# A change to a kernel

A Trainium2 kernel in raw Bass. Each change is traced through the code before it is run; then its result is given, and at the end why.

## The inputs

From the reference program:

~~~python
D_MODEL = 1024
BATCH = 1
SEQ = 256
DEPTH = 2
D_FF = 2816
FFN_HALF = 0.5
DN_HEAD_DIM = 128
DN_HEADS = D_MODEL // 128
DN_WIDTH = DN_HEADS * DN_HEAD_DIM
DN_CONV = 4
DN_CHUNK = 64
SB_HEAD_DIM = 128
SB_HEADS = D_MODEL // 128
SB_WIDTH = SB_HEADS * SB_HEAD_DIM
SB_BLOCK = 128
IN_SIZES = (3 * DN_WIDTH, DN_WIDTH, DN_HEADS, DN_HEADS, SB_WIDTH, SB_WIDTH, SB_WIDTH, D_MODEL, D_MODEL)
N_IN = 4 * DN_WIDTH + 2 * DN_HEADS + 3 * SB_WIDTH + 2 * D_MODEL
RMS_EPS = 1e-6
L2_EPS = 1e-6
GRID_W = 64
Q_BLOCK = 128
ROPE_THETA = 10000.0
EPS = 1e-6
MLA_HEADS = 6
MLA_NOPE = 64
MLA_ROPE = 32
MLA_V = 64
MLA_Q_RANK = 256
MLA_KV_RANK = 128
GQA_HEADS = 6
GQA_KV_HEADS = 2
GQA_DIM = 64
GMLP_GROUPS = 4
GMLP_DIM = 64
GMLP_CHUNK = 128
W_A = MLA_HEADS * MLA_V
W_B = GQA_HEADS * GQA_DIM
W_C = GMLP_GROUPS * GMLP_DIM
D_MIX = W_A + W_B + W_C
IN_SPLITS = (MLA_Q_RANK, MLA_KV_RANK, MLA_ROPE, W_B, GQA_KV_HEADS * GQA_DIM, GQA_KV_HEADS * GQA_DIM, 2 * W_C)
D_IN = 1568
MEM_HEADS = 4
def setup_inputs(seed=0):
    out = dict(first_inputs(seed))
    for name, value in second_inputs(seed + 1).items():
        if name != "x":
            out[name + "_2"] = value
    return out
def setup_inputs(seed=0):
    import zlib
    import numpy as np
    out = dict(_drawn_inputs(seed))
    spreads = {}
    factors = {'mla_q_norm_2': 3.368,
     'gqa_q_norm_2': 4.169,
     'gqa_k_norm_2': 4.681,
     'gmlp_v_norm_2': 3.744,
     'gmlp_b_s_2': 4.189,
     'mem_x_norm_2': 8.0,
     'mem_kv_norm_2': 8.0,
     'ffn_conv_b_2': 8.0}
    for name, (base, spread) in spreads.items():
        noise = np.random.default_rng([zlib.crc32(name.encode()), seed]).standard_normal(out[name].shape)
        drawn = base * np.exp(spread * noise) if base else spread * noise
        out[name] = __import__('jax').numpy.asarray(drawn.astype(out[name].dtype))
    for name, factor in factors.items():
        out[name] = (out[name] * factor).astype(out[name].dtype)
    return out
~~~

## The kernel

This version passes the check below. Parts that the changes do not touch are left out, as marked.

~~~python
from contextlib import ExitStack
from itertools import chain
import numpy as np
import concourse.bass as bass
from concourse import mybir
F32 = mybir.dt.float32
F32R = mybir.dt.float32r
ALU = mybir.AluOpType
ACT = mybir.ActivationFunctionType
AX_X = mybir.AxisListType.X
P = 128
D = 1024
S = 256
ST = S // P
KB = D // P
# ... lines 16 to 18 left out
DEPTH = 2
RING = 3
UNIT = 2048
# ... lines 22 to 36 left out
MLA_DK, NOPE, ROPE = 96, 64, 32
MIX2_UNITS = 9 + 4 + 4 + 2 + 2
LAYER2_TURNS = (MIX2_UNITS + FFN_UNITS) // RING
V2_MIX, V2_CQ, V2_CKV, V2_GQ, V2_GK, V2_ON, V2_MEMX, V2_MEMKV, V2_FFN, V2_CB, V2_BS = 0, 8, 10, 11, 12, 13, 21, 29, 37, 45, 89
# ... lines 41 to 53 left out
def constants():
# ... lines 55 to 73 left out
    before = (j < i).astype(np.float32)
# ... lines 75 to 87 left out
    by_token = lambda v: v.T.reshape(ST, P, ROPE).transpose(1, 0, 2).reshape(P, ST * ROPE)
# ... lines 89 to 116 left out
DELTA_PE = Steps(["turned"] + sum([[f"p{i}"] + (["eg"] if i == 2 else []) + [f"q{i}"] for i in range(LEVELS)], [])
                 + ["uw", "kv0", "ws1", "o", "osum"])
DELTA_ACT = Steps(["blocks", "uw", "query", "osq", "ors"])
DELTA_DVE = Steps(sum([[f"p{i}", f"y{i}"] + ([f"x{i}"] if i + 1 < LEVELS else []) for i in range(LEVELS)], [])
                  + ["qdec", "s0", "v1", "osq"])
PRE_ACT = Steps(["sq", "rs"])
SB_PE = Steps(["z", "tri", "pv"])
SB_ACT = Steps(["soft", "w", "o"])
SB_DVE = Steps(["nsp", "ex", "o"])
ROWS_ACT = Steps(["ln", "eg", "high"])
ROWS_DVE = Steps(["y", "g", "beg", "low", "cols"])
ROW_LOW = 32
def scores_order(n):
    return ["s0", "s1", "t0", "v0"] + sum([[f"t{i}"] + ([f"s{i + 1}"] if i + 1 < n else []) + [f"v{i}"] for i in range(1, n)], [])
# ... lines 131 to 139 left out
ME_BATCHES = 2
ME_ORDER = [f"{kind}{b}" for kind in "stv" for b in range(ME_BATCHES)]
ME_PE = Steps(ME_ORDER)
ME_ACT = Steps([f"{kind}{b}" for kind in ("e", "pt", "oh") for b in range(ME_BATCHES)])
# ... lines 144 to 150 stand in the diff
FIRST_SILU, SECOND_SILU = 7, 1
UNSCALED_AT = 4
PIECE_ORDER = [(n, t) for n in range(2) for t in range(ST)]
def pair_units(c):
# ... lines 155 to 165 left out
PARTS = 4
# ... lines 167 to 171 left out
def plan(units, weights):
    parts = [(u, i) for u in units for i in range(PARTS)]
    ends = [round(len(parts) * sum(weights[:i + 1]) / sum(weights)) for i in range(len(weights))]
    return [parts[a:b] for a, b in zip([0] + ends, ends)]
numbers = lambda units: [MIX1_ORDER.index(u) for u in units]
DELTA_PLAN = sum((plan(numbers(units), (DELTA_WEIGHT if at else FRONT_WEIGHT + DELTA_WEIGHT)) for at, units in enumerate(DELTA_BG)), [])
# ... lines 178 to 185 stand in the diff
    n = 128 if kind in "ba" or (kind, int(c)) == ("gb", 3) else 256
    start = {"q": 0, "k": D, "v": 2 * D, "z": 3 * D, "b": B_COL, "a": A_COL, "sq": SB_COL, "sk": SB_COL + D,
             "sv": SB_COL + 2 * D, "ga": GA_COL, "gb": GB_COL, "wa": 0, "wb": 0, "wo": 0}[kind]
    return kind, c, start + int(256 * c), n
# ... lines 190 to 195 left out
def build_program(nc, a, const, out):
    ctx = ExitStack()
    with ctx:
        def sb(name, shape, dt=F32):
            return ctx.enter_context(nc.sbuf_tensor("sb_" + name, shape, dt))
        def sem(name):
            return ctx.enter_context(nc.semaphore(name))
        ps = ctx.enter_context(nc.psum_tensor("ps", [P, 8, 512], F32))
# ... lines 204 to 206 left out
        x = sb("x", [P, ST, D])
        hT_both = sb("hT", [P, 2, KB, S], F32R)
        hT_h, hT_l = (hT_both[:, i] for i in range(2))
        o_h = sb("o_h", [P, KB, S], F32R)
# ... lines 211 to 216 stand in the diff
        sq = sb("sq", [P, 2, 512])
        rs = sb("rs", [P, 2, 512])
        decay, attn, yinv = (sb(n, [P, 512]) for n in ("decay", "attn", "yinv"))
        quad = sb("quad", [P, 4, 512])
# ... lines 221 to 244 left out
        sqf = sq[:].rearrange("p a n -> p (a n)")
        rsf = rs[:].rearrange("p a n -> p (a n)")
        act_parts, last_act = ([o[:, i:i + 2, :].rearrange("p a n -> p (a n)") for o in (o_h, o_l)] for i in (0, 2))
# ... lines 248 to 250 left out
        junk = kT[:].rearrange("p (t k) n -> p t (k n)", t=ST)
        memx = quad[:].rearrange("p (t k) n -> p t (k n)", t=ST)
        mem_k = quad[:, 0:2, :].rearrange("p a (k n) -> p (a k) n", n=S)
        mem_v = quad[:, 2:4, :]
# ... lines 255 to 283 left out
        hi_ready, lo_ready, unit_done = sem("hi_ready"), sem("lo_ready"), sem("unit_done")
# ... lines 285 to 303 left out
        me_pe, me_act, me_dve = sem("me_pe"), sem("me_act"), sem("me_dve")
        mem_loaded, mem_rstd, mem_kv = sem("mem_loaded"), sem("mem_rstd"), sem("mem_kv")
# ... lines 306 to 322 left out
        def _(sp):
            def load(b, k, src, kk, n):
                slot = k % RING
                sp.wait_ge(lo_ready, RING * b + (k + 1))
                sp.sem_inc(loads_begun, 1)
                dst = raw[:, slot, 0:kk * n].rearrange("p (k n) -> p k n", k=kk)
                sp.dma_start(dst, src).then_inc(raw_loaded[slot], 16)
            def load_heads(b, k, src):
# ... lines 331 to 335 left out
                for h in range(2):
                    for j in range(3):
                        done = heads_loaded[k % 2] if h + j else raw_loaded[slot]
                        sp.dma_start(dst[:, :, j, h, :], src[:, :, h, j, :]).then_inc(done, 16)
            def load_pieces(b, k, l):
# ... lines 341 to 345 left out
                sp.dma_start(dst[:, :, 0:n0], cols("w_in_2", l, c0, n0)).then_inc(raw_loaded[slot], 16)
                sp.dma_start(dst[:, :, n0:n0 + n1], cols("w_in_2", l, c1, n1)).then_inc(pieces_loaded, 16)
            def cols(w, l, c0, n):
                return of_layer(w, l)[:, :, bass.ds(c0, n)].rearrange("o (k p) n -> p (o k) n", p=P)
# ... lines 350 to 370 left out
            for l in range(DEPTH):
                b = LAYER1_TURNS * l
                ffn("ffn1_w_in", "ffn1_w_out", l, b, rest_of_constants if l == 0 else None)
                for r in range(MIX1_UNITS):
                    kind, _, c0, n = mix1_unit(r)
                    w = {"wa": "w_branch_a", "wb": "w_branch_b", "wo": "w_out"}.get(kind, "w_in")
                    load(b + NCH, r, cols(w, l, c0, n), 8, n)
                ffn("ffn2_w_in", "ffn2_w_out", l, b + (FFN_UNITS + MIX1_UNITS) // RING, next_vectors if l + 1 < DEPTH else None)
            with sp.Fori(0, DEPTH) as l:
# ... lines 380 to 387 left out
                for at, name, n in ((V2_MIX, "mix_norm_2", 8), (V2_CQ, "mla_q_norm_2", 2), (V2_CKV, "mla_kv_norm_2", 1),
                                    (V2_ON, "out_norm_2", 8), (V2_MEMX, "mem_x_norm_2", 8), (V2_MEMKV, "mem_kv_norm_2", 8),
# ... lines 390 to 400 left out
                for r in range(len(W2_COLS)):
# ... lines 402 to 404 left out
                    c0, n = W2_COLS[r]
                    if r in (2, 3):
                        load_heads(b, r, of_layer("w_in_2", l)[:, 512 * (r - 2):512 * (r - 1), c0:c0 + n])
                    else:
# ... lines 409 to 420 stand in the diff
            sp.wait_ge(x_ready, updates(6 * DEPTH - 1))
            sp.dma_start(gain_row, a["final_norm_2"].partition_broadcast(P)).then_inc(start_loaded, 16)
            for t, c in ((0, slice(0, D)), (1, slice(D // 2, D))):
                sp.wait_ge(out_ready, t + 1)
# ... lines 425 to 427 left out
        def _(pool):
            pool.sem_inc(lo_ready, RING)
            for u, width in enumerate(WIDTHS):
# ... lines 431 to 442 left out
        def _(pe):
# ... lines 444 to 446 left out
            def weights(k, kk, n):
                slot = k % RING
                return [w[:, slot, 0:kk * n].rearrange("p (k n) -> p k n", k=kk) for w in (hi, lo)]
            def arrived(b, k):
                pe.wait_ge(lo_ready, RING * b + (k + RING + 1))
            def high_arrived(b, k):
                pe.wait_ge(hi_ready, RING * b + (k + 1))
# ... lines 454 to 460 left out
            def feature_major(b, k, src, bank, q=None):
                arrived(b, k)
                wh, wl = weights(k, KB, 256)
                for i in range(2):
                    for c in range(KB):
                        if q is not None and i == 0 and c % 2 == 0:
                            pe.wait_ge(h_ready, 4 * q + (c // 2 + 1))
                        ins = product(ps[:, bank, i * S:(i + 1) * S],
                                      [((wh[:, c, i * P:(i + 1) * P], wl[:, c, i * P:(i + 1) * P]), (src[0][:, c, :], src[1][:, c, :]))],
                                      c == 0, c == KB - 1)
                return ins
            def token_major(b, k, src, dst, n=256, kk=8, c0=0, w=256):
                arrived(b, k)
                wh, wl = weights(k, kk, n)
                for t in range(ST):
                    tt = slice(t * P, (t + 1) * P)
                    ins = product(dst(t), [((src[0][:, c, tt], src[1][:, c, tt]), (wh[:, c, c0:c0 + w], wl[:, c, c0:c0 + w])) for c in range(kk)])
                return ins
            def wide(b, k, bank):
                high_arrived(b, k)
                wh, wl = weights(k, KB, 256)
                for i in range(2):
                    for c in range(KB):
                        mm(ps[:, bank + i, :].rearrange("p (h n) -> p h n", h=2), wh[:, c, i * P:(i + 1) * P], hT_both[:, :, c, :],
                           start=c == 0, stop=False, skip_group_check=True)
                arrived(b, k)
                for i in range(2):
                    for c in range(KB):
                        ins = mm(ps[:, bank + i, 0:S], wl[:, c, i * P:(i + 1) * P], hT_h[:, c, :],
                                 start=False, stop=c == KB - 1, skip_group_check=True)
                return ins
            hT, oT = (hT_h, hT_l), (o_h, o_l)
            def warm(bank):
                for _ in range(WARM):
                    nc.tensor.transpose(ps[:, bank, 0:P], ident, ident)
            def turn(g, bank):
                for i in range(2):
                    for t in range(ST):
# ... lines 499 to 513 stand in the diff
                    ins.then_inc(unit_done, 1)
            def unscaled_part(b, k, bank, q, k0, k1):
                if k0 == 0:
                    arrived(b, k)
                w = weights(k, KB, 256)
                for t in range(ST):
                    tt_ = slice(t * P, (t + 1) * P)
                    for c in range(k0, k1):
                        if t == 0 and c % 2 == 0:
                            pe.wait_ge(h_ready, 4 * q + (c // 2 + 1))
                        for n, (o, wt) in enumerate(((o_h, w[0]), (o_l, w[0]), (o_h, w[1]))):
                            ins = mm(ps[:, bank, t * S:(t + 1) * S], o[:, (c + UNSCALED_AT) % KB, tt_], wt[:, c, :],
                                     start=(t, c, n) == (0, 0, 0), stop=(c, n) == (KB - 1, 2), skip_group_check=True)
                if k1 == KB:
                    ins.then_inc(unit_done, 1)
            def turn_row(e, bank):
# ... lines 530 to 536 stand in the diff
                if early < 4:
                    pe.wait_ge(x_ready, updates(n))
                    for g in range(early, 4):
                        turn(g, banks[g])
                    feature_part(b, u1, bank1, q, 0, split_at, True, src)
                    turn_row(e, row_bank)
                    feature_part(b, u0, bank0, q, split_at, KB, True, src)
                    feature_part(b, u1, bank1, q, split_at, KB, True, src)
                else:
                    turn_row(e, row_bank)
                    feature_part(b, u1, bank1, q, 0, KB, True, src)
            def ffn(f, b, gate_read, G0, next_n=None, last_up=None, vectors=None):
# ... lines 549 to 551 left out
                def down(bb, k, first, last):
                    arrived(bb, k)
                    wh, wl = weights(k, 2, D)
                    act_h, act_l = last_act if last else act_parts
                    for at, (n, t) in enumerate(PIECE_ORDER):
# ... lines 557 to 561 left out
                        for i in range(2):
                            c = slice(i * S + t * P, i * S + (t + 1) * P)
                            e = slice(n * 512, (n + 1) * 512)
                            pairs.append(((act_h[:, c], act_l[:, c]), (wh[:, i, e], wl[:, i, e])))
# ... lines 566 to 571 left out
                feature_major(b, 3, hT, SECOND_UP).then_inc(unit_done, 1)
                pe.wait_ge(act_ready, F0 + 2)
                down(b, 4, True, False)
                def turn_of(j, last_up=None):
# ... lines 576 to 580 left out
                    else:
                        feature_major(b + j, 3, hT, last_up).then_inc(unit_done, 1)
# ... lines 583 to 595 left out
            def quarters(b, r, src, bank, n=256, by_token=False, q=None):
                wh, wl = weights(r, KB, n)
                work = []
                for w, acts in ((wh, src), (wl, src[0:1])):
                    for i in range(ST if by_token else n // P):
                        blk = slice(i * P, (i + 1) * P)
                        for k in range(KB):
                            for act in acts:
                                pair = (act[:, k, blk], w[:, k, :]) if by_token else (w[:, k, blk], act[:, k, :])
                                work.append((ps[:, bank, i * S:(i + 1) * S], pair, k, w is wl))
                high_arrived(b, r)
                low = False
                for part in range(PARTS):
                    for at in range(len(work) * part // PARTS, len(work) * (part + 1) // PARTS):
                        dst, (left, right), k, of_low = work[at]
                        if of_low and not low:
                            arrived(b, r)
                            low = True
                        if q is not None and k % 2 == 0:
                            pe.wait_ge(h_ready, 4 * q + (k // 2 + 1))
                        ins = mm(dst, left, right, start=at == 0, stop=of_low and k == KB - 1, skip_group_check=True)
                    if part == PARTS - 1:
                        ins.then_inc(unit_done, 1)
                    yield
            def unit1_parts(l, b, r):
                kind, c, _, n = mix1_unit(r)
# ... lines 622 to 649 left out
            def delta(l):
# ... lines 651 to 686 left out
                pe.wait_ge(rows_dve, ROWS_DVE.at(l, "cols"))
# ... lines 688 to 692 left out
                for c in range(NPAIR):
                    g = NPAIR * l + c
                    wa = lambda name: pe.wait_ge(dl_act, DELTA_ACT.at(g, name))
                    wv = lambda name: pe.wait_ge(dl_dve, DELTA_DVE.at(g, name))
# ... lines 697 to 772 left out
            def stick(l, c):
                g = NPAIR * l + c
                wa = lambda name: pe.wait_ge(sb_act, SB_ACT.at(g, name))
                wv = lambda name: pe.wait_ge(sb_dve, SB_DVE.at(g, name))
# ... lines 777 to 812 left out
            def mixer1(l, b, q):
# ... lines 814 to 823 left out
                wh, wl = weights(2, KB, 256)
# ... lines 825 to 873 left out
            def weights_out(pbuf, bank):
                for i in range(2):
                    for kt in range(ST):
                        for t in range(ST):
                            ins = nc.tensor.transpose(ps[:, bank + i, kt * S + t * P:kt * S + (t + 1) * P],
                                                      pbuf[:, (i * ST + t) * S + kt * P:(i * ST + t) * S + (kt + 1) * P], ident)
                return ins
            def mixer2(l, b, q):
                wa = lambda name: pe.wait_ge(m2_act, M2_ACT.at(l, name))
                wv = lambda name: pe.wait_ge(m2_dve, M2_DVE.at(l, name))
# ... lines 884 to 923 left out
                gmlp = lambda u: token_major(b, u, hT, lambda t: ps[:, u + 1, t * S:(t + 1) * S]).then_inc(unit_done, 1)
# ... lines 925 to 927 left out
                mm(ps[:, 0, 0:S], cc("ones"), kT[:, 0, :], start=True, stop=False)
                mm(ps[:, 0, 0:S], cc("ones"), kT[:, 1, :], start=False, stop=True)
                mm(ps[:, 0, S:2 * S], cc("ones"), kT[:, 2, :], start=True, stop=True)
                mm(ps[:, 2, :], cc("halves"), flat(kT[:, 3:5, :]), start=True, stop=True)
                mm(ps[:, 3, :], cc("halves"), flat(kT[:, 5:7, :]), start=True, stop=True).then_inc(m2_pe, 1)
# ... lines 933 to 935 left out
                wv("kr")
# ... lines 937 to 940 left out
                wv("gn")
# ... lines 942 to 944 left out
                wv("cn")
                arrived(b, 7)
                w = weights(7, 2, 576)
# ... lines 948 to 952 left out
                wv("kpe")
                arrived(b, 8)
                w = weights(8, 1, 768)
# ... lines 956 to 959 left out
                for j in range(3):
                    ins = mm(ps[0:96, QB[j], :], cc("rot")[0:96, 0:96], flat(kT[0:96, 2 * j:2 * j + 2, :]), start=True, stop=True)
                    if j:
                        ins.then_inc(m2_pe, 1)
                wv("gr")
                for t in range(ST):
                    tt_ = slice(t * P, (t + 1) * P)
                    vals = tuple(v[:, 0, :].rearrange("p (h e) -> p h e", h=MLA_H)[:, :, NOPE:P] for v in w)
# ... lines 968 to 970 left out
                def turn_out(i):
                    for j in range(2):
                        k = (2 * i + j + OUT_AT) % KB
                        for t in range(ST):
# ... lines 975 to 985 stand in the diff
                                    pe.wait_ge(h_ready, 4 * (q + 2) + (p // 2 + 1))
                                k = (p + OUT_AT) % KB
                                for act in acts:
                                    ins = mm(ps[:, 4 + m, t * S:(t + 1) * S], act[:, k, t * P:(t + 1) * P], w[:, k, :],
                                             start=(p, t) == (0, 0) and w is wh and act is hT_h, stop=p == KB - 1 and w is wl, skip_group_check=True)
                            if between is not None and w is wh and t == 0:
                                between()
                    return ins
                def attention():
                    yield
                    for step in scores_order(M2_BATCHES):
                        kind, beta = step[0], int(step[1:])
                        bank = 2 * (beta % 2)
                        if kind == "s":
                            if beta == 0:
                                wa("kv")
                            wv(("qr", "qr1")[beta] if beta < 2 else f"o{beta - 2}")
                            for t in range(ST):
                                for i in range(2):
                                    tt_ = slice(t * P, (t + 1) * P)
                                    if beta < 3:
                                        left, right = kT[0:96, 2 * beta + i, tt_], vT[0:96, 2 * beta + i, :]
# ... lines 1008 to 1012 left out
                            if beta == 0:
                                wv("vn")
# ... lines 1015 to 1019 left out
                        elif kind == "t":
                            wa(f"e{beta}")
                            weights_out((sqf, rsf)[beta % 2], 4).then_inc(m2_pe, 1)
                            if beta == M2_BATCHES - 1:
                                wv("segs")
                                wv(f"o{beta - 1}")
                                for i in range(2):
                                    turn_out(i)
                        else:
                            wa(f"pt{beta}")
                            buf = (qT[:, 4:8, :], zT[:, 0:4, :])[beta % 2]
                            for i in range(2):
                                for t in range(ST):
                                    dst = ps[:, bank, (i * ST + t) * 64:(i * ST + t + 1) * 64]
                                    for kt in range(ST):
                                        if beta < 3:
                                            c0 = kt * 384 + 64 * (2 * beta + i)
                                            val = flat(zT[:, 4:7, :])[:, c0:c0 + 64]
# ... lines 1038 to 1042 left out
                def mem_parts(r):
                    if r == 10:
                        wv("mix")
                    if r >= 11:
                        pe.wait_ge(mem_kv, 4 * l + (r - 10))
                    return quarters(b, r, oT, 7 - (r - 9) % 2, by_token=r >= 11)
                with_units(attention(), MEM_PLAN, mem_parts)
# ... lines 1050 to 1054 left out
                        turn_out(i)
                out_half(1, 0, 4, turn_middle)
                for m in range(2):
                    out_half(m, 4, KB).then_inc(unit_done, 1)
# ... lines 1059 to 1065 stand in the diff
            def memory(l, b, q):
# ... lines 1067 to 1079 stand in the diff
                                ins = mm(ps[:, bank + i, t * S:(t + 1) * S], qT[:, h, t * P:(t + 1) * P], mem_k[:, h, :], start=True, stop=True)
# ... lines 1081 to 1091 stand in the diff
                            for kt in range(ST):
                                val = mem_v[:, kt, h * P:(h + 1) * P]
                                ins = mm(ps[:, bank, i * S:(i + 1) * S], val, buf[:, i * ST + kt, :], start=kt == 0, stop=kt == ST - 1)
                        ins.then_inc(me_pe, 1)
                def out_part(m, t, c0, c1):
                    wh, wl = weights(19 + m, 4, 512)
                    tt_ = slice(t * P, (t + 1) * P)
                    return product(ps[:, 4 + 2 * m + t, :], [((o_h[:, c, tt_], o_l[:, c, tt_]), (wh[:, c, :], wl[:, c, :])) for c in range(c0, c1)],
                                   c0 == 0, c1 == 4)
                arrived(b, 19)
                for beta in range(ME_BATCHES):
                    wv(f"ol{beta}")
# ... lines 1104 to 1106 left out
                arrived(b, 20)
# ... lines 1108 to 1112 left out
            for l in range(DEPTH):
# ... lines 1114 to 1119 left out
                enter(3 * l + (3 * DEPTH + 2), n + 2, q + 4, bf, ((0, 0), (1, 1)), TURN_BANKS, ROW_BANK, 2)
# ... lines 1121 to 1124 left out
        def _(act):
# ... lines 1126 to 1128 left out
            def split(b, k, width=UNIT):
                slot = k % RING
                act.wait_ge(raw_loaded[slot], 16 * b + 16 * (k // RING + 1))
                act.wait_ge(unit_done, RING * b + (k + 1))
                fn(hi[:, slot, 0:width], raw[:, slot, 0:width], ACT.Copy).then_inc(hi_ready, 1)
            def mix_split(b, r):
                split(b, r, mix1_width(r))
# ... lines 1136 to 1143 left out
            def high_pair(q, g, gain, dst, bank, at=0):
                act.wait_ge(tr_ready, 4 * q + (g + 1))
                for i in range(2):
                    k = 2 * g + i
                    ins = fn(dst[:, (k + at) % KB, :], ps[:, bank, i * S:(i + 1) * S], ACT.Copy, scale=gain(k))
                ins.then_inc(hh_ready, 1)
# ... lines 1150 to 1159 left out
            def take_row(e, bank):
                act.wait_ge(row_turned, e + 1)
                fn(row[:], ps[:, bank, 0:S], ACT.Copy).then_inc(row_ready, 1)
            def enter(e, n, q, gain, banks, row_bank, early, next_split, dst=hT_h):
                squares(n)
                next_split(0)
                for g in range(early, 4):
                    high_pair(q, g, gain, dst, banks[g])
                diagonal()
                take_row(e, row_bank)
                next_split(1)
# ... lines 1171 to 1188 left out
            def evac1(l, r):
                kind, c, _, n = mix1_unit(r)
# ... lines 1191 to 1206 left out
                fn(dst, v, ACT.Copy).then_inc(bank_free[bank], 1)
# ... lines 1208 to 1219 left out
            def pre_squares(l, c):
# ... lines 1221 to 1224 left out
                fn(levels[:, 1, :].rearrange("p (k n) -> p k n", n=S), kT[:, sl, :], ACT.Square).then_inc(pre_act, 1)
# ... lines 1226 to 1228 left out
            def delta(l):
                two = lambda v: v.rearrange("p (k n) -> p k n", n=S)
# ... lines 1231 to 1252 left out
                for c in range(NPAIR):
                    g = NPAIR * l + c
                    sl = slice(2 * c, 2 * c + 2)
                    wp = lambda name: act.wait_ge(dl_pe, DELTA_PE.at(g, name))
                    wv = lambda name: act.wait_ge(dl_dve, DELTA_DVE.at(g, name))
# ... lines 1258 to 1270 left out
                    fn(w_k[:], ps[:, 5, :], ACT.Copy).then_inc(dl_act, 1)
# ... lines 1272 to 1285 left out
                    fn(two(sq[:, 0, :]), ps[:, 6:8, 0:S], ACT.Square).then_inc(dl_act, 1)
# ... lines 1287 to 1292 left out
            def stick(l, c):
                g = NPAIR * l + c
                wp = lambda name: act.wait_ge(sb_pe, SB_PE.at(g, name))
                wv = lambda name: act.wait_ge(sb_dve, SB_DVE.at(g, name))
# ... lines 1297 to 1323 left out
                fn(hT_h[:, sl, :], ps[:, 6, :].rearrange("p (k n) -> p k n", n=S), ACT.Copy).then_inc(sb_act, 1)
# ... lines 1325 to 1348 left out
            def mixer1(l, b, gain):
# ... lines 1350 to 1360 left out
                for g in range(4):
                    act.wait_ge(exact_ready, 4 * l + (g + 1))
                    sl = slice(2 * g, 2 * g + 2)
                    fn(hT_h[:, sl, :], exact[:, sl, :], ACT.Copy).then_inc(exact_high, 1)
# ... lines 1365 to 1442 left out
            def done(b, r):
                act.wait_ge(unit_done, RING * b + (r + RING + 1))
            def two_next(b, r):
                if r + 2 < MIX2_UNITS:
                    split(b, r + 2, MIX2_WIDTHS[r + 2])
            def mixer2(l, b, q):
                wp = lambda name: act.wait_ge(m2_pe, M2_PE.at(l, name))
                wv = lambda name: act.wait_ge(m2_dve, M2_DVE.at(l, name))
                sig = lambda ins: ins.then_inc(m2_act, 1)
                two = lambda v: v.rearrange("p (k n) -> p k n", n=S)
# ... lines 1453 to 1507 left out
                def mem_out(r):
                    m = (r - 9) % 2
                    done(b, r)
                    dst = mem_k[:, 2 * m:2 * m + 2, :] if r < 11 else mem_v[:, :, S * m:S * (m + 1)]
                    fn(dst, two(ps[:, 7 - m, :]), ACT.Copy).then_inc(mem_kv, 1)
                segs = ((0, 384), (384, 768), (768, D))
                spare = levels[:].rearrange("p (t k) n -> p t (k n)", t=ST)
                def segment(i):
# ... lines 1516 to 1520 left out
                    sig(fn(rstd[:, 2 * i:2 * i + 2], rstd[:, 2 * i:2 * i + 2], ACT.Exp, scale=-0.5))
                def early(beta):
                    if beta == M2_SEG_AFTER:
                        wv(f"o{beta - 1}")
                        segment(2)
                        segment(0)
                def out_highs(i0, i1):
                    for i in range(i0, i1):
                        high_pair(q + 2, i, gain_out, hT_h, i, OUT_AT)
                order = scores_order(M2_BATCHES)
                softmaxes = attention([order[0], order[2], order[1]] + order[3:], wp, wv, sig, lambda n: (MLA_DK if n < 3 else 64) ** -0.5,
                                      (qT[:, 4:8, :], zT[:, 0:4, :]), (4, 4), early, lambda: out_highs(0, 2))
                with_units(chain((None,), softmaxes), MEM_PLAN, b, mem_out)
                wv(f"o{M2_BATCHES - 1}")
                segment(1)
                out_highs(2, 4)
            def attention(order, wp, wv, sig, scale, pts, bank, after, last=None):
                for step in order:
                    kind, beta = step[0], int(step[1:])
                    w = beta % 2
                    if kind == "s":
                        wv(f"mx{beta}")
                        pbuf = (sqf, rsf)[w]
                        for i in range(2 * ST):
                            ins = fn(pbuf[:, i * S:(i + 1) * S], ps[:, 2 * w + i // ST, (i % ST) * S:(i % ST + 1) * S], ACT.Exp,
                                     bias=negmax[:, w, i:i + 1], scale=scale(beta), accum_out=psum_p[:, w, i:i + 1])
                        sig(ins)
                    elif kind == "t":
                        wp(step)
                        sig(fn(pts[w], ps[:, bank[w]:bank[w] + 2, :].rearrange("p b (k n) -> p (b k) n", n=S), ACT.Copy))
                        if beta == M2_BATCHES - 1:
                            last()
                    else:
                        after(beta)
                    yield
            def memory(l, b, n, q):
                wp = lambda name: act.wait_ge(me_pe, ME_PE.at(l, name))
                wv = lambda name: act.wait_ge(me_dve, ME_DVE.at(l, name))
# ... lines 1559 to 1574 stand in the diff
                    act.wait_ge(gate_used, G0 + j + 1)
                    act.wait_ge(act_ready, F0 + j + 1)
                    fn(dst, decay[:].rearrange("p (k n) -> p k n", n=S), ACT.Silu).then_inc(sil_ready, 1)
                silu(0, in_one(FIRST_SILU))
                split(b, 4)
                split(b, 5)
                silu(1, in_one(SECOND_SILU))
                split(b, 6)
                with act.Fori(1, NCH - 2) as j:
                    split(b + j, 4)
                    split(b + j, 5)
                    split(b + j, 6)
                    act.wait_ge(up_used, G0 + j + 2)
                    silu(j + 1, ps[:, UP_PAIR:UP_PAIR + 2, S:2 * S])
                split(b + (NCH - 2), 4)
                split(b + (NCH - 2), 5)
                silu(NCH - 1, halves(GATE_PAIR))
            def gain2(at):
                return lambda k: vec2[:, at + k:at + k + 1]
            def gain_out(k):
                return gain2(V2_ON)((k + OUT_AT) % KB)
            for l in range(DEPTH):
# ... lines 1597 to 1599 left out
                split(b, 0)
                act.preload_act_table_set(LOGS)
                act.wait_ge(mem_loaded, 16 * l + 16)
                for t in range(ST):
                    own.link(fn((sqf, rsf)[t], memx[:, t, :], ACT.Square, accum_out=ss[:, 6 + t:7 + t]))
                    rsqrt(rstd[:, 6 + t:7 + t], ss[:, 6 + t:7 + t], 1.0 / D).then_inc(mem_rstd, 1)
                act.wait_ge(pieces_loaded, 32 * l + 16)
                split(b, 1, MIX2_WIDTHS[1])
                act.wait_ge(vec_ready, l + (DEPTH + 1))
                for g in range(4):
                    high_pair(q, g, gain2(V2_MIX), hT_h, AFTER_FFN_BANKS[g])
                act.wait_ge(heads_loaded[0], 80 * l + 80)
                two_next(b, 0)
                squares(n)
                diagonal()
# ... lines 1615 to 1621 stand in the diff
                split(bf, 0)
                split(bf, 1)
                for g in range(2):
                    high_pair(q + 4, g, gain2(V2_FFN), hT_h, TURN_BANKS[g])
                enter(3 * l + (3 * DEPTH + 2), n + 2, q + 4, gain2(V2_FFN), TURN_BANKS, ROW_BANK, 2, lambda i: split(bf, 2 + i))
# ... lines 1627 to 1631 left out
            fn(result[:, 1, 0:D // 2], result[:, 1, 0:D // 2], ACT.Copy, scale=rstd[:, 1:2]).then_inc(last_half, 1)
# ... lines 1633 to 1635 left out
        def _(dve):
# ... lines 1637 to 1639 left out
            def low_pair(q, g, gain, dst_h, dst_l, bank, at=0):
                dve.wait_ge(hh_ready, 4 * q + (g + 1))
                for i in range(2):
                    k = 2 * g + i
                    to = (k + at) % KB
                    ins = stt(out=dst_l[:, to, :], in0=ps[:, bank, i * S:(i + 1) * S], scalar=gain(k), in1=dst_h[:, to, :].bitcast(F32),
                              op0=ALU.mult, op1=ALU.subtract)
                ins.then_inc(h_ready, 1)
# ... lines 1648 to 1655 left out
            def halve(h, l_, src):
                own.link(V.tensor_copy(h, src))
                return tt(l_, src, h.bitcast(F32), ALU.subtract)
# ... lines 1659 to 1661 left out
            def add_ffn(f, b, scale, lows=None, scale_memory=None):
                for at, (n, t) in enumerate(PIECE_ORDER):
# ... lines 1664 to 1677 left out
            def ffn(f, b, e, bank_of_first=0, lows=None, take_vectors=None, scale_memory=None):
                F0 = NCH * f
                def chunk(bb, kg, ku, kd, j, parts=act_parts, one_gate=None, one_up=None):
# ... lines 1681 to 1691 left out
                    h, l_ = (v.rearrange("p (k n) -> p k n", n=S) for v in parts)
                    halve(h, l_, up).then_inc(act_ready, 1)
# ... lines 1694 to 1706 left out
            def evac1(l, b, r, blocks=(0, 1)):
                kind, c, _, n = mix1_unit(r)
# ... lines 1709 to 1729 left out
                elif kind == "wa":
                    dve.wait_ge(gates_ready, l + 1)
                    tt(zT[:, sl, :], zT[:, sl, :], src, ALU.mult).then_inc(bank_free[bank], 1)
                elif kind == "wb":
                    own.link(tt(src, vT[:, sl, :], src, ALU.mult))
                    own.link(tt(src, src, zT[:, sl, :], ALU.add))
                    halve(o_h[:, sl, :], o_l[:, sl, :], src).then_inc(merged_ready, 1)
# ... lines 1737 to 1749 left out
            def delta(l):
                four = lambda v: v.rearrange("p (k n) -> p k n", n=P)
                two = lambda v: v.rearrange("p (k n) -> p k n", n=S)
# ... lines 1753 to 1790 left out
                def stored(c):
                    sl = slice(2 * c, 2 * c + 2)
                    halve(o_h[:, sl, :], o_l[:, sl, :], ps[:, 6:8, 0:S]).then_inc(out_done, 1)
# ... lines 1794 to 1798 left out
                for c in range(NPAIR):
                    g = NPAIR * l + c
                    sl = slice(2 * c, 2 * c + 2)
                    wp = lambda name: dve.wait_ge(dl_pe, DELTA_PE.at(g, name))
# ... lines 1803 to 1832 left out
                    tt(two(q_dec[:]), qT[:, sl, :], two(ps[:, 6, :]), ALU.mult).then_inc(dl_dve, 1)
# ... lines 1834 to 1857 left out
            def stick(l, c):
                g = NPAIR * l + c
                wp = lambda name: dve.wait_ge(sb_pe, SB_PE.at(g, name))
                wa = lambda name: dve.wait_ge(sb_act, SB_ACT.at(g, name))
                sl = slice(2 * c, 2 * c + 2)
                two = lambda v: v.rearrange("p (k n) -> p k n", n=S)
# ... lines 1864 to 1875 left out
                tt(hT_l[:, sl, :], two(ps[:, 6, :]), hT_h[:, sl, :].bitcast(F32), ALU.subtract).then_inc(sb_dve, 1)
# ... lines 1877 to 1888 left out
            def mixer1(l, b):
# ... lines 1890 to 1900 left out
                for g in range(4):
# ... lines 1902 to 1905 left out
                    tt(hT_l[:, c, :], exact[:, c, :], hT_h[:, c, :].bitcast(F32), ALU.subtract).then_inc(exact_low, 1)
# ... lines 1907 to 1932 left out
                dve.wait_ge(rows_dve, ROWS_DVE.at(l, "cols"))
# ... lines 1934 to 1957 left out
            def gain2(at):
                return lambda k: vec2[:, at + k:at + k + 1]
# ... lines 1960 to 2000 left out
            def mixer2(l, b, q):
                wp = lambda name: dve.wait_ge(m2_pe, M2_PE.at(l, name))
                wa = lambda name: dve.wait_ge(m2_act, M2_ACT.at(l, name))
                me = lambda name: dve.wait_ge(m2_dve, M2_DVE.at(l, name))
                sig = lambda ins: ins.then_inc(m2_dve, 1)
                v2 = lambda c: vec2[:, c:c + 1]
                two = lambda v: v.rearrange("p (k n) -> p k n", n=S)
# ... lines 2008 to 2052 left out
                wp("qrope")
# ... lines 2054 to 2056 left out
                wp("qrope2")
                tt(turned[:, 4:6, :], two(ps[h, 5, :]), over(cc("sina")[h, :], 2), ALU.mult)
                rope(4, 6)
                def mixed():
                    own.link(tt(qT[:, 0:4, :], qT[:, 0:4, :], over(cc("cosb"), 4), ALU.mult))
                    for i in range(2):
                        ins = tt(qT[:, 2 * i:2 * i + 2, :], qT[:, 2 * i:2 * i + 2, :], two(turned_g[i]), ALU.add)
                    wp("mix")
# ... lines 2065 to 2069 left out
                    sig(ins)
# ... lines 2071 to 2073 left out
                def top(beta):
                    maxima(beta, wp, sig, MLA_DK if beta < 3 else 64)
                top(0)
                mixed()
                for beta in range(M2_BATCHES):
                    if beta + 1 < M2_BATCHES:
                        top(beta + 1)
                    if beta == M2_SEG_AFTER + 1:
# ... lines 2082 to 2085 left out
                        sig(ins)
                    if beta == M2_BATCHES - 1:
                        for i in range(2):
                            low_pair(q + 2, i, gain_out, hT_h, hT_l, i, OUT_AT)
                    wp(f"v{beta}")
# ... lines 2091 to 2096 left out
                    sig(ins)
                wa("seg1")
                for t in range(ST):
                    seg(1, t).then_inc(xn_ready, 1)
# ... lines 2101 to 2112 stand in the diff
                own.link(V.tensor_reduce(negmax[:, w, :], ps[:, 2 * w:2 * w + 2, :].rearrange("p b (t n) -> p (b t) n", n=S), AX_X, ALU.max))
                sig(ts(negmax[:, w, :], negmax[:, w, :], -float(dk) ** -0.5, None, ALU.mult))
            def memory(l, b, n, q):
# ... lines 2116 to 2125 stand in the diff
                    maxima(beta, wp, sig, P)
                for beta in range(ME_BATCHES):
                    pbuf = (sqf, rsf)[beta]
                    wa(f"e{beta}")
# ... lines 2130 to 2132 left out
                    sig(ins)
                for beta in range(ME_BATCHES):
                    wa(f"oh{beta}")
                    sl = slice(2 * beta, 2 * beta + 2)
                    sig(tt(o_l[:, sl, :], ps[:, 2 * beta, :].rearrange("p (k n) -> p k n", n=S), o_h[:, sl, :].bitcast(F32), ALU.subtract))
                for at, (m, t) in enumerate(PIECE_ORDER):
# ... lines 2139 to 2144 left out
                    if at >= 2:
                        low_pair(q + 4, at - 2, gain2(V2_FFN), hT_h, hT_l, TURN_BANKS[at - 2])
                for g in range(2, 4):
                    low_pair(q + 4, g, gain2(V2_FFN), hT_h, hT_l, TURN_BANKS[g])
            def conv_ffn(l, b):
# ... lines 2150 to 2167 left out
                def chunk(bb, kg, ku, kd, j, parts=act_parts, one_gate=None, one_up=None, silu=ps[:, UP_PAIR:UP_PAIR + 2, S:2 * S]):
# ... lines 2169 to 2182 left out
                    h, l_ = (v.rearrange("p (k n) -> p k n", n=S) for v in parts)
                    halve(h, l_, up).then_inc(act_ready, 1)
# ... lines 2185 to 2208 left out
            early, late = slice(0, D // 2), slice(D // 2, D)
            tt(result[:, 1, early], x[:, 1, early], gain_row[:, early], ALU.mult).then_inc(last_scaled, 1)
# ... lines 2211 to 2231 left out
~~~

## The check

Each version is built for the chip and then run in the instruction-level simulator with its race detector on. The run must end, and the outputs must be finite and agree with the reference within bounds. A version can fail by a data race, a semaphore race, a deadlock, NaN or inf, wrong values, a read of memory that it has not written, or a refusal by the build. The simulator fills memory that was never written with NaN and refuses most reads of bytes that still belong to an earlier tile.

## Change 1, to the kernel above

~~~diff
--- before.py
+++ after.py
@@ -144,7 +144,7 @@
 ME_DVE = Steps(["q0", "q1"] + [f"{kind}{b}" for kind in ("mx", "pn", "ol") for b in range(ME_BATCHES)])
 TURN_BANKS, ROW_BANK = (2, 3, 4, 5), 6
 AFTER_FFN_BANKS, AFTER_FFN_ROW = (2, 3, 4, 6), 5
-MEMORY_BANKS, MEMORY_ROW = (0, 1, 2, 3), 4
+MEMORY_BANKS, MEMORY_ROW, MEM_PT = (0, 1, 2, 3), 4, (4, 2)
 MIX2_ROW, MEMX_BANKS, VEC2_BANK = 7, (5, 7, 6, 4), 1
 AFTER_MIX_GATE = 7
 GATE_PAIR, UP_PAIR, SECOND_UP = 2, 0, 0
@@ -178,8 +178,9 @@
 SB_PLAN = plan(numbers(SB_BG[0]), [3, 2, 0]) + plan(numbers(SB_BG[1]), 3 * SB_WEIGHT)
 MEM_WEIGHT = {"s0": 1, "s1": 2.9, "t0": 0, f"t{M2_BATCHES - 1}": 3, f"v{M2_BATCHES - 1}": 0}
 OUT_AT = 6
-MEM_PLAN = plan(range(9, 13), [3] + [MEM_WEIGHT[step] if step in MEM_WEIGHT else {"s": 1.5, "t": 0.3, "v": 1.5}[step[0]]
+MEM_PLAN = plan(range(9, 12), [3] + [MEM_WEIGHT[step] if step in MEM_WEIGHT else {"s": 1.5, "t": 0.3, "v": 1.5}[step[0]]
                                      for step in scores_order(M2_BATCHES)])
+MEM_OUT, MEM_Q, MEM_V1 = 12, 16, 18
 LAYER1_TURNS = (2 * FFN_UNITS + MIX1_UNITS) // RING
 def mix1_unit(r):
     kind, c = MIX1_ORDER[r]
@@ -211,6 +212,8 @@
         o_l = sb("o_l", [P, KB, S], F32R)
         qT = sb("qT", [P, KB, S])
         kT = sb("kT", [P, KB, S])
+        with nc.sbuf_tensor("sb_early", [P, 2, KB // 2, S], F32R) as early_halves:
+            early_parts = tuple(early_halves[:, i] for i in range(2))
         vT = sb("vT", [P, KB, S])
         zT = sb("zT", [P, KB, S])
         tok = sb("tok", [P, ST, D])
@@ -409,12 +412,13 @@
                         load(b, r, cols("w_in_2", l, c0, n), 8, n)
                 load(b, 7, rows("mla_w_uq_2", l, 0, 256), 2, 576)
                 load(b, 8, rows("mla_w_ukv_2", l, 0, 128), 1, 768)
-                for m in range(4):
+                for m in range(3):
                     load(b, 9 + m, cols("mem_w_kv_2", l, 256 * m, 256), 8, 256)
                 for m in range(4):
-                    load(b, 13 + m, cols("w_out_2", l, 256 * m, 256), 8, 256)
+                    load(b, MEM_OUT + m, cols("w_out_2", l, 256 * m, 256), 8, 256)
                 for m in range(2):
-                    load(b, 17 + m, cols("mem_w_q_2", l, 256 * m, 256), 8, 256)
+                    load(b, MEM_Q + m, cols("mem_w_q_2", l, 256 * m, 256), 8, 256)
+                load(b, MEM_V1, cols("mem_w_kv_2", l, 256 * 3, 256), 8, 256)
                 for m in range(2):
                     load(b, 19 + m, cols("mem_w_o_2", l, 512 * m, 512), 4, 512)
                 ffn("ffn_w_up_2", "ffn_w_down_2", l, b + MIX2_UNITS // RING)
@@ -499,15 +503,17 @@
                         k = 2 * g + i
                         ins = nc.tensor.transpose(ps[:, bank, i * S + t * P:i * S + (t + 1) * P], x[:, t, k * P:(k + 1) * P], ident)
                 ins.then_inc(tr_ready, 1)
-            def feature_part(b, k, bank, q, k0, k1, landed=True, src=(hT_h, hT_l)):
+            def feature_part(b, k, bank, q, k0, k1, landed=True, src=None):
                 if k0 == 0 and landed:
                     arrived(b, k)
                 wh, wl = weights(k, KB, 256)
+                src = src or (lambda c: hT)
                 for i in range(2):
                     for c in range(k0, k1):
                         if i == 0 and c % 2 == 0:
                             pe.wait_ge(h_ready, 4 * q + (c // 2 + 1))
-                        for n, (wt, h) in enumerate(((wh, src[0]), (wl, src[0]), (wh, src[1]))):
+                        h_, l_ = src(c)
+                        for n, (wt, h) in enumerate(((wh, h_), (wl, h_), (wh, l_))):
                             ins = mm(ps[:, bank, i * S:(i + 1) * S], wt[:, c, i * P:(i + 1) * P], h[:, c, :],
                                      start=(i, c, n) == (0, 0, 0), stop=(c, n) == (KB - 1, 2), skip_group_check=True)
                 if k1 == KB:
@@ -530,7 +536,7 @@
                 pe.wait_ge(diag_ready, e + 1)
                 ins = mm(ps[:, bank, 0:S], cc("ones"), diag, start=True, stop=True)
                 ins.then_inc(row_turned, 1)
-            def enter(e, n, q, b, units, banks, row_bank, early, landed=True, src=(hT_h, hT_l)):
+            def enter(e, n, q, b, units, banks, row_bank, early, landed=True, src=None):
                 (u0, bank0), (u1, bank1) = units
                 split_at = 2 * early
                 feature_part(b, u0, bank0, q, 0, split_at, landed, src)
@@ -975,11 +981,11 @@
                             ins = nc.tensor.transpose(ps[:, i, j * S + t * P:j * S + (t + 1) * P], tok[:, t, k * P:(k + 1) * P], ident)
                     ins.then_inc(tr_ready, 1)
                 def out_half(m, p0, p1, between=None):
-                    high_arrived(b, 13 + m)
-                    wh, wl = weights(13 + m, KB, 256)
+                    high_arrived(b, MEM_OUT + m)
+                    wh, wl = weights(MEM_OUT + m, KB, 256)
                     for w, acts in ((wh, hT), (wl, hT[0:1])):
                         if w is wl:
-                            arrived(b, 13 + m)
+                            arrived(b, MEM_OUT + m)
                         for t in range(ST):
                             for p in range(p0, p1):
                                 if w is wh and t == 0 and p % 2 == 0:
@@ -1059,7 +1065,7 @@
                 for m in range(1, 4):
                     if m >= 2:
                         pe.wait_ge(x_ready, 4 * n + (m - 1))
-                        for _ in quarters(b, 13 + m, hT, 4 + m % 2, by_token=True):
+                        for _ in quarters(b, MEM_OUT + m, hT, 4 + m % 2, by_token=True):
                             pass
                     pe.wait_ge(x_ready, 4 * n + m)
                     turn(m - 1, MEMORY_BANKS[m - 1])
@@ -1067,13 +1073,15 @@
                 wa = lambda name: pe.wait_ge(me_act, ME_ACT.at(l, name))
                 wv = lambda name: pe.wait_ge(me_dve, ME_DVE.at(l, name))
                 n = 3 * l + (3 * DEPTH + 1)
-                enter(3 * l + (3 * DEPTH + 1), n, q + 3, b, ((17, 6), (18, 7)), MEMORY_BANKS, MEMORY_ROW, 3, src=oT)
+                enter(3 * l + (3 * DEPTH + 1), n, q + 3, b, ((MEM_Q, 6), (MEM_Q + 1, 7)), MEMORY_BANKS, MEMORY_ROW, 3,
+                      src=lambda c: early_parts if c < 4 else hT)
+                second_values = quarters(b, MEM_V1, oT, 6, by_token=True)
                 for step in ME_ORDER:
                     kind, beta = step[0], int(step[1:])
                     bank = 2 * (beta % 2)
                     if kind == "s":
                         wv(f"q{beta}")
-                        pe.wait_ge(mem_kv, 4 * l + 4)
+                        pe.wait_ge(mem_kv, 4 * l + 2)
                         for i in range(2):
                             h = 2 * beta + i
                             for t in range(ST):
@@ -1081,11 +1089,15 @@
                         ins.then_inc(me_pe, 1)
                     elif kind == "t":
                         if beta == 0:
-                            warm(6)
+                            for _ in range(PARTS - 1):
+                                next(second_values)
                         wv(f"pn{beta}")
-                        weights_out((sqf, rsf)[beta % 2], 4 + bank).then_inc(me_pe, 1)
+                        weights_out((sqf, rsf)[beta % 2], MEM_PT[beta]).then_inc(me_pe, 1)
+                        if beta == 0:
+                            next(second_values)
                     else:
                         wa(f"pt{beta}")
+                        pe.wait_ge(mem_kv, 4 * l + 3 + beta)
                         buf = (kT[:, 4:8, :], zT[:, 0:4, :])[beta % 2]
                         for i in range(2):
                             h = 2 * beta + i
@@ -1559,16 +1571,19 @@
                 sig = lambda ins: ins.then_inc(me_act, 1)
                 two = lambda v: v.rearrange("p (k n) -> p k n", n=S)
                 two_next(b, 15)
-                high_pair(q + 3, 0, gain2(V2_MEMX), o_h, MEMORY_BANKS[0])
+                high_pair(q + 3, 0, gain2(V2_MEMX), early_parts[0], MEMORY_BANKS[0])
                 two_next(b, 16)
                 for g in range(1, 3):
-                    high_pair(q + 3, g, gain2(V2_MEMX), o_h, MEMORY_BANKS[g])
-                enter(3 * l + (3 * DEPTH + 1), n, q + 3, gain2(V2_MEMX), MEMORY_BANKS, MEMORY_ROW, 3, lambda i: split(b, 19 + i), o_h)
+                    high_pair(q + 3, g, gain2(V2_MEMX), early_parts[0] if g < 2 else hT_h, MEMORY_BANKS[g])
+                enter(3 * l + (3 * DEPTH + 1), n, q + 3, gain2(V2_MEMX), MEMORY_BANKS, MEMORY_ROW, 3, lambda i: split(b, 19 + i))
                 def out_high(beta):
                     wp(f"v{beta}")
                     sig(fn(o_h[:, 2 * beta:2 * beta + 2, :], two(ps[:, 2 * beta, :]), ACT.Copy))
-                for _ in attention(ME_ORDER, wp, wv, sig, lambda n: P ** -0.5, (kT[:, 4:8, :], zT[:, 0:4, :]), (4, 6), out_high):
-                    pass
+                softmaxes = attention(ME_ORDER, wp, wv, sig, lambda n: P ** -0.5, (kT[:, 4:8, :], zT[:, 0:4, :]), MEM_PT, out_high)
+                for step, _ in zip(ME_ORDER, softmaxes):
+                    if step == "t0":
+                        done(b, MEM_V1)
+                        fn(mem_v[:, :, S:2 * S], two(ps[:, 6, :]), ACT.Copy).then_inc(mem_kv, 1)
             def conv_ffn(l, b):
                 F0, G0 = NCH * l + 2 * NCH * DEPTH, NCH * l
                 def silu(j, dst):
@@ -1615,7 +1630,7 @@
                 for g in range(4):
                     high_pair(q + 1, g, gain2(V2_MEMKV), o_h, MEMX_BANKS[g])
                 mixer2(l, b, q)
-                for r in range(13, 15):
+                for r in range(MEM_OUT, MEM_OUT + 3):
                     two_next(b, r)
                 memory(l, b, n + 1, q)
                 bf = b + MIX2_UNITS // RING
@@ -2101,12 +2116,12 @@
                 for i in range(2, 4):
                     low_pair(q + 2, i, gain_out, hT_h, hT_l, i, OUT_AT)
                 for m in range(4):
-                    dve.wait_ge(unit_done, RING * b + (13 + m + RING + 1))
+                    dve.wait_ge(unit_done, RING * b + (MEM_OUT + m + RING + 1))
                     c = slice(S * m, S * (m + 1))
                     src = ps[:, 4 + m % 2, :].rearrange("p (t n) -> p t n", n=S)
                     tt(x[:, :, c], x[:, :, c], src, ALU.add).then_inc(x_ready, 1)
                     if m >= 1:
-                        low_pair(q + 3, m - 1, gain2(V2_MEMX), o_h, o_l, MEMORY_BANKS[m - 1])
+                        low_pair(q + 3, m - 1, gain2(V2_MEMX), *(early_parts if m < 3 else (hT_h, hT_l)), MEMORY_BANKS[m - 1])
             def maxima(beta, wp, sig, dk):
                 wp(f"s{beta}")
                 w = beta % 2
@@ -2116,10 +2131,10 @@
                 wp = lambda name: dve.wait_ge(me_pe, ME_PE.at(l, name))
                 wa = lambda name: dve.wait_ge(me_act, ME_ACT.at(l, name))
                 sig = lambda ins: ins.then_inc(me_dve, 1)
-                low_pair(q + 3, 3, gain2(V2_MEMX), o_h, o_l, MEMORY_BANKS[3])
+                low_pair(q + 3, 3, gain2(V2_MEMX), hT_h, hT_l, MEMORY_BANKS[3])
                 dve.wait_ge(row_ready, 3 * l + (3 * DEPTH + 2))
                 for m in range(2):
-                    dve.wait_ge(unit_done, RING * b + (17 + m + RING + 1))
+                    dve.wait_ge(unit_done, RING * b + (MEM_Q + m + RING + 1))
                     two = lambda v: v.rearrange("p (k n) -> p k n", n=S)
                     sig(tt(qT[:, 2 * m:2 * m + 2, :], two(ps[:, 6 + m, :]), over(row[:], 2), ALU.mult))
                 for beta in range(ME_BATCHES):
~~~

### Trace

1. Hunks in order.
 - Constants: `MEM_PT = (4, 2)` names the banks for the transposed memory weights. `MEM_PLAN` covers units 9 to 11 instead of 9 to 12. `MEM_OUT, MEM_Q, MEM_V1 = 12, 16, 18`.
 - Buffers: `early_halves`, [P, 2, 4, 256] F32R, is opened in a `with` that closes before `vT` is made.
 - SP: units are now 9-11 memory keys and first values, 12-15 `w_out_2`, 16-17 `mem_w_q_2`, 18 second values, 19-20 `mem_w_o_2`.
 - PE: `feature_part` takes `src` as a function of c. `out_half` and `quarters` are renumbered. `enter` gets units 16 and 17. `second_values` (unit 18, bank 6) runs around `t0`. The waits on `mem_kv` change, and the weights go to banks 4-5 and 2-3.
 - ACT: the high halves go to `early_parts[0]` or `hT_h`. There is a fourth `mem_kv` copy at `t0`, and the loop of `two_next` is r = 12..14.
 - DVE: the low halves go to `early_parts[1]` or `hT_l`, with renumbered `unit_done` waits.

2. Storage: do the early halves fit, and whose bytes are they? The tensor takes 2·4·256·4 = 8192 bytes per partition, and `vT` takes 8·256·4 = 8192. The closed `with` lets `vT` take the same bytes, so no net growth is indicated. The printed mixer reads of `vT` are the score operands `vT[0:96, 2 * beta + i, :]`. The early halves are written after `tr_ready` for q+3, whose turns follow the output projection on the PE, and the PE completes matmuls in program order by the Trainium skill's TensorE page. Those printed reads are over. The left-out lines hold other `vT` uses, which cannot be traced.

3. Operands: `lambda c: early_parts if c < 4 else hT` reads index c in 0..3 from the early halves and c in 4..7 from `hT`. ACT writes pairs g = 0, 1 (k 0..3) into `early_parts[0]` and g = 2, 3 (k 4..7) into `hT_h`. DVE's m - 1 = 0, 1 go to the early pair, m = 3 gives g = 2 to `hT`, and `memory` sends g = 3 to `hT`. Every index is written under the name it is read by, behind `h_ready`.

4. Memory values: are the `mem_kv` counts right? Per layer the copies for units 9, 10, 11 give 4l+1 to 4l+3, and the copy at `t0` gives 4l+4. Scores need both key halves: 4l+2. `v0` reads heads 0 and 1, columns 0..255, at 4l+3; `v1` reads columns 256..511 at 4l+4. The new copy writes `mem_v[:, :, S:2 * S]` from bank 6, where `quarters` put unit 18. The counts close.

5. Banks in `memory`: `t1` goes to banks 2-3, where `s1` lay. It waits `pn1`; DVE's `pn1` follows `wa("e1")`, so ACT's reads are over. `v1` to bank 2 waits `pt1`. Bank 6 was read by `q0`, and the PE passed `wv("q1")` before `second_values`. Output bank 6 comes after `v1`, which waited for 4l+4. No overlap appears.

6. `oT` for unit 18: `o_h` now keeps the memory input until `out_high(0)`, which waits `v0`; `v0` follows unit 18 on the PE. The low halves wait `oh`. That closes as well.

7. Ring: does each split wait only for units that can already finish? `done(b, r)` waits RING·b + r + 4, so finishing unit r brings `unit_done` to that value. `split(b, k)` waits `unit_done` ≥ RING·b + k + 1, which is the completion of unit k - 3. Completions come in unit order: 12 and 13 from `out_half`, 14 and 15 from `quarters`, 16 and 17 from `feature_part`, 18 from `second_values`.
 - r = 12, 13, 14: splits 14, 15, 16 wait for units 11, 12, 13.
 - `two_next(b, 15)`: split 17 waits for unit 14. Unit 14 needs `x_ready` 4n+1 from DVE and its own split, already issued. It ends.
 - `two_next(b, 16)`: split 18 waits for unit 15. The PE runs that as m = 3 after the turns of m = 1 and 2. It ends.
 - `lambda i: split(b, 19 + i)`: split 19 waits for RING·b + 20, that is unit 16.

8. What is unit 16? Under the earlier numbering it was the last `w_out_2` unit, finished before `enter`. Now it is `MEM_Q`, the first query unit, run inside `enter` itself. On ACT, `enter` issues `squares(n)`, `next_split(0)`, then `for g in range(early, 4): high_pair(...)`, `diagonal()`, `take_row`. With early = 3, split 19 therefore stands ahead of `high_pair` for g = 3.

9. Can unit 16 finish without that pair? On the PE, `enter` runs `feature_part(b, u0, bank0, q, 0, split_at, ...)` with split_at = 6, which gives no increment because k1 is 6. It then waits `x_ready`, does `turn(3)`, runs part 0..6 of unit 17 and calls `turn_row`, which holds `pe.wait_ge(diag_ready, e + 1)`. Only afterwards comes `feature_part(b, u0, bank0, q, 6, 8, ...)`, whose c = 6 waits `h_ready` 4·(q+3) + 4; its k1 == KB end gives `unit_done`.
 - `h_ready` at that value comes from DVE's `low_pair(q + 3, 3, ...)`, which waits `hh_ready` 4·(q+3) + 4.
 - That increment is ACT's `high_pair` g = 3, queued behind split 19. ACT's `diagonal()` is behind it too.

10. Could another increment lift `unit_done` to RING·b + 20? Unit 17 ends after unit 16 in PE order, and unit 18 follows `enter`. DVE's own wait `RING * b + (MEM_Q + m + RING + 1)` gives RING·b + 20 for m = 0, so 20 is indeed unit 16's completion. Before the change the same wait meant the fourth output unit, done by then; split 20 waited for the first query unit and stood after `take_row`, where it could be met. The renumbering moved the query units down by one, while the two `next_split` calls still carry 19 and 20.

11. Does the ACT queue let the later pair pass the wait? The Trainium skill's PSUM page gives ScalarE a strict FIFO queue, so `high_pair` cannot overtake the stalled split.

12. Weighing: storage, counts and banks close on the printed lines. Steps 7 to 11 form a closed cycle in the first layer's memory block, on every schedule. ACT waits for unit 16, the PE waits for `diag_ready` and then for the fourth `h_ready`, and DVE waits for the fourth `hh_ready`. The forecast is a deadlock.

Verdict before the run: it deadlocks (chance of passing: 4 in 100).

### Result

The version deadlocked.

~~~text
DeadlockException: Deadlock detected!
simulate(): machine quiescent with 62 timeline(s) still parked — deadlock:
  core 0 I-12669: parked on SemWait { wait: SyncWait { sync_type: semaphore, id: 130, ant_name: Some("diag_ready"), wait_mode: sem_ge_imm, wait_value: Some(8), wait_reg: None }, receive_overhead_ns: 29 }
  core 0 I-12
~~~

## Trying a fix

Steps 8 to 10 found it: `diag_ready` value 8 in the first printed line is the PE's `e + 1` for `MEMORY_ROW` at l = 1 or a neighbouring entry (the message is cut). Split 19 must follow `high_pair` for g = 3, `diagonal()` and `take_row`.

~~~diff
--- before.py
+++ after.py
@@ -1576,5 +1576,6 @@
                 for g in range(1, 3):
                     high_pair(q + 3, g, gain2(V2_MEMX), early_parts[0] if g < 2 else hT_h, MEMORY_BANKS[g])
-                enter(3 * l + (3 * DEPTH + 1), n, q + 3, gain2(V2_MEMX), MEMORY_BANKS, MEMORY_ROW, 3, lambda i: split(b, 19 + i))
+                enter(3 * l + (3 * DEPTH + 1), n, q + 3, gain2(V2_MEMX), MEMORY_BANKS, MEMORY_ROW, 3,
+                      lambda i: [split(b, 19 + j) for j in range(2 * i)])
                 def out_high(beta):
                     wp(f"v{beta}")
~~~

The call with i = 0 now issues nothing, and the call with i = 1 issues splits 19 and 20 in order after `take_row`. They wait for units 16 and 17, which the PE can then finish with ACT's last pair and diagonal already issued; neither needs anything later from ACT. Split order, slots and counts stay as they were. The remaining risk is a race on `vT` bytes or another fault in left-out lines that the deadlock hid. Chance of passing: 80 in 100.

The patched version passed the check.

The pass confirms that moving split 19 behind `take_row` breaks the cycle; the patched version was not run on a chip. It cures the fault and keeps the change whole, giving up only a split issued ahead of the last `high_pair`; shifting the earlier `two_next` calls could put split 18 there. The cause's "at l = 1 or a neighbouring entry" is false: e is `3 * l + (3 * DEPTH + 1)`, so `e + 1` is 8 at l = 0 and would be 11 at l = 1.

## Why change 1 failed

The deciding rule is in the code's waits, with the Trainium skill's strict FIFO for ScalarE: a split may wait only for a unit that can finish without anything queued later on ACT. Before the change unit 16 was the last `w_out_2` unit, which protected the same `19 + i`. A chip would hang too: the skill's page on hangs lists unsatisfiable semaphore waits as a cause.

The trace in hindsight. The forecast was right. One detail of step 2 is false: the turns for q+3 do not all follow the output projection, since on the PE `turn(0)` runs before units 14 and 15 and `turn(1)` before unit 15. The printed score reads of `vT` come before all of these, so that step's conclusion about them stands. Step 2 is also wrong to give these as the printed mixer reads of `vT`: DVE's `evac1` reads it too, in `tt(src, vT[:, sl, :], src, ALU.mult)`. That read belongs to the first mixer and comes earlier on DVE than the `x_ready` increments that the turns for q+3 wait for, so it is over as well. Steps 7 to 11 decided it, and they hold. The message confirms the PE's end of the cycle; ACT's and DVE's waits rest on the code. The body of `diagonal()` is left out, so that it leads to `diag_ready` is inferred from the names and from where the PE is parked.

Step 2 rested partly on left-out `vT` uses, as it said. The failing run stopped before the later banks and `mem_kv` waits of steps 4 to 6 were exercised in full. The patched version keeps that layout and passed the check, so the checker finds no fault there.

To carry over. When units of a ring are renumbered, recompute for every split which earlier unit its wait now names, and check that this unit can finish without anything queued later on the splitting engine; look above all for unit numbers left literal, such as `19 + i`.
